# A change to a kernel

A Trainium2 kernel in raw Bass. Each change is traced through the code before it is run; then its result is given, and at the end why.

## The inputs

From the reference program:

~~~python
D_MODEL = 1024
BATCH = 1
SEQ = 1024
DEPTH = 1
DEC_BATCH = 8
DEC_SEQ = 1
PAST_LEN = 8192
PAGE_SIZE = 128
CONV_DIM = D_MODEL // 2
CONV_GROUPS = 8
CONV_WIDTH = 3
N_HEADS = 8
V_HEAD_DIM = (D_MODEL - CONV_DIM) // N_HEADS
QK_NOPE_DIM = 64
QK_ROPE_DIM = 32
Q_RANK = 384
KV_RANK = 256
MIX_DIM = CONV_DIM + N_HEADS * V_HEAD_DIM
IN_DIM = 3 * CONV_DIM + Q_RANK + KV_RANK + QK_ROPE_DIM
D_FF = -(-8 * D_MODEL // 768) * 256
ROPE_THETA = 10000.0
Q_BLOCK = 128
LN_EPS = 1e-5
RMS_EPS = 1e-6
ALPHA = (2 * DEPTH) ** 0.25
BETA = (8 * DEPTH) ** -0.25
SM_SCALE = (QK_NOPE_DIM + QK_ROPE_DIM) ** -0.5
NEG_INF = -1e30
kernel_name = 'hymba_conv_mla_deepnorm_adaln_step'
_drawn_inputs = setup_inputs
def setup_inputs(seed: int = 0) -> dict:
    key = jax.random.key(seed)
    ks = jax.random.split(key, 26)
    f32 = jnp.float32
    n_pages = PAST_LEN // PAGE_SIZE
    n_phys = (5 * DEC_BATCH * n_pages) // 4
    def nrm(k, shape, s):
        return jax.random.normal(k, shape, f32) * s
    page_table = jax.random.permutation(ks[5], n_phys)[:DEC_BATCH * n_pages].reshape(DEC_BATCH, n_pages).astype(jnp.int32)
    return {
        'x_prompt': nrm(ks[0], (BATCH, SEQ, D_MODEL), 1.0),
        'x_sample': nrm(ks[1], (DEC_BATCH, DEC_SEQ, D_MODEL), 1.0),
        'cache_latent': nrm(ks[2], (DEPTH, n_phys, PAGE_SIZE, KV_RANK), 1.0),
        'cache_k_rope': nrm(ks[3], (DEPTH, n_phys, PAGE_SIZE, QK_ROPE_DIM), 1.0),
        'state_conv': nrm(ks[4], (DEPTH, DEC_BATCH, CONV_WIDTH - 1, CONV_DIM), 1.0),
        'page_table': page_table,
        'c_prompt': nrm(ks[6], (BATCH, D_MODEL), 1.0),
        'c_sample': nrm(ks[7], (DEC_BATCH, D_MODEL), 1.0),
        'w_ada': nrm(ks[8], (DEPTH, D_MODEL, 6 * D_MODEL), 0.1 * D_MODEL ** -0.5),
        'b_ada': nrm(ks[9], (DEPTH, 6 * D_MODEL), 0.01),
        'w_in': nrm(ks[10], (DEPTH, D_MODEL, IN_DIM), D_MODEL ** -0.5),
        'conv_w': nrm(ks[11], (DEPTH, CONV_WIDTH, CONV_DIM), CONV_WIDTH ** -0.5),
        'g_q': 1.0 + nrm(ks[12], (DEPTH, Q_RANK), 0.02),
        'g_kv': 1.0 + nrm(ks[13], (DEPTH, KV_RANK), 0.02),
        'w_uq': nrm(ks[14], (DEPTH, Q_RANK, N_HEADS, QK_NOPE_DIM + QK_ROPE_DIM), Q_RANK ** -0.5),
        'w_uk': nrm(ks[15], (DEPTH, KV_RANK, N_HEADS, QK_NOPE_DIM), KV_RANK ** -0.5),
        'w_uv': nrm(ks[16], (DEPTH, KV_RANK, N_HEADS, V_HEAD_DIM), KV_RANK ** -0.5),
        'w_o': nrm(ks[17], (DEPTH, MIX_DIM, D_MODEL), BETA * MIX_DIM ** -0.5),
        'ln1_g': 1.0 + nrm(ks[18], (DEPTH, D_MODEL), 0.02),
        'ln1_b': nrm(ks[19], (DEPTH, D_MODEL), 0.01),
        'w_gate': nrm(ks[20], (DEPTH, D_MODEL, D_FF), D_MODEL ** -0.5),
        'w_up': nrm(ks[21], (DEPTH, D_MODEL, D_FF), D_MODEL ** -0.5),
        'w_down': nrm(ks[22], (DEPTH, D_FF, D_MODEL), BETA * D_FF ** -0.5),
        'ln2_g': 1.0 + nrm(ks[23], (DEPTH, D_MODEL), 0.02),
        'ln2_b': nrm(ks[24], (DEPTH, D_MODEL), 0.01),
    }
def setup_inputs(seed=0):
    import zlib
    import numpy as np
    out = dict(_drawn_inputs(seed))
    spreads = {}
    factors = {'cache_latent': 8.0,
     'cache_k_rope': 8.0,
     'g_q': 8.0,
     'g_kv': 2.703,
     'ln1_g': 2.79,
     'ln1_b': 5.432,
     'ln2_g': 2.904,
     'ln2_b': 5.696}
    for name, (base, spread) in spreads.items():
        noise = np.random.default_rng([zlib.crc32(name.encode()), seed]).standard_normal(out[name].shape)
        drawn = base * np.exp(spread * noise) if base else spread * noise
        out[name] = __import__('jax').numpy.asarray(drawn.astype(out[name].dtype))
    for name, factor in factors.items():
        out[name] = (out[name] * factor).astype(out[name].dtype)
    return out
~~~

## The kernel

This version passes the check below. Parts that the changes do not touch are left out, as marked.

~~~python
from contextlib import ExitStack
import concourse.bass as bass
from concourse import mybir
F32 = mybir.dt.float32
F32R = mybir.dt.float32r
I32 = mybir.dt.int32
U32 = mybir.dt.uint32
ALU = mybir.AluOpType
ACT = mybir.ActivationFunctionType
AX_X = mybir.AxisListType.X
P = 128
D = 1024
KD = D // P
SEQ = 1024
NS = 8
# ... lines 16 to 20 left out
QR, KVR = 384, 256
# ... lines 22 to 24 left out
PAST = 8192
NPG = PAST // PAGE
NAT = QR + KVR + ROPE
# ... lines 28 to 32 left out
class Order:
    def __init__(self, eng, sem, base=0):
        self.eng, self.sem, self.base, self.n = eng, sem, base, 0
# ... lines 36 to 39 left out
    def wait(self):
        self.eng.wait_ge(self.sem, self.base + self.n)
    def then(self, ins):
        self.mark(ins).wait()
def wait(eng, sem, value):
    if not isinstance(value, int) or value > 0:
        eng.wait_ge(sem, value)
class Core:
    def __init__(self, nc, ctx):
        self.nc, self.ctx = nc, ctx
        self.stage_sems = []
        self.ps = ctx.enter_context(nc.psum_tensor("ps", [P, 8, 512], F32))
        self.ident = self.sb("ident", [P, P])
        self.modT = self.sb("modT", [P, 6 * KD, NS + 1])
# ... lines 54 to 56 left out
    def sem(self, name):
        self.stage_sems.append(self.nc.alloc_semaphore(name=name))
        return self.stage_sems[-1]
# ... lines 60 to 65 left out
TOK = 16
NGR = NS * PAST // (P * TOK)
GPS = NGR // NS
# ... lines 69 to 81 stand in the diff
        def sb(name, shape, dt=F32):
            return scope.enter_context(nc.sbuf_tensor(name, shape, dt))
        sem = core.sem
        ps, ident, modT = core.ps, core.ident, core.modT
        ring = sb("ring", [P, RING, TOK * KVR])
        kraw = sb("kr_raw", [P, RING, TOK, ROPE])
# ... lines 88 to 98 left out
        o_all = sb("o_all", [P, 2, GPS, KVR + 1])
# ... lines 100 to 104 left out
        mod_part = sb("mod_part", [P, 2, 512])
        gather4 = sb("gather4", [P, NS + 1])
# ... lines 107 to 113 left out
        bT = sb("bT", [P, 6 * KD])
# ... lines 115 to 132 left out
        m4 = sb("m4", [P, 2, GPS])
        e4 = sb("e4", [P, 2, GPS])
        o_row = sb("o_row", [P, 2, OW])
        lat_s, kr_s, s_new, q32, zk, idx = S["lat_s"], S["kr_s"], S["s_new"], S["q32"], S["zk"], S["idx"]
        TILES_AT, PTURN, PO, SUM, MOD = range(4), 4, 5, 6, 7
# ... lines 138 to 144 stand in the diff
        ada_sum, mod_out, ident_ok, idx_ok = sem("ada_sum"), sem("mod_out"), S["ident_ok"], sem("idx_ok")
        act1, pe1, dve1, out1 = sem("act1"), sem("pe1"), sem("dve1"), sem("out1")
        dve1_order, kn_read = sem("dve1_order"), sem("kn_read")
# ... lines 148 to 154 left out
        w_ada = io["w_ada"][0].rearrange("(k p) n -> p k n", p=P)
# ... lines 156 to 158 left out
        A = {n: i + 1 for i, n in enumerate(["silu_c", "nat_part", "sq_q", "sq_kv", "root"])}
        E = {n: i + 1 for i, n in enumerate(["cT", "bxT", "wukT0", "wukT1", "wukT2", "wukT3", "proj_part", "proj",
                                             "cqT", "latT", "q", "qT", "q_lat", "q_blocks", "k_new"])}
        V = {n: i + 1 for i, n in enumerate(["bxT", "cT", "wukT", "uT", "mean", "cqn", "lat", "kr",
                                             "cqT", "latT", "q", "qT", "q_lat"])}
        SLOTS = NGR + 6
# ... lines 165 to 185 stand in the diff
                sp.dma_start(crow[0:NS, :], io["c_sample"]).then_inc(c_in, 16)
                sp.dma_start(crow[NS:NS + 1, :], io["c_prompt"]).then_inc(c_in, 16)
                sp.dma_start(brow[:], io["b_ada"].rearrange("l (m p) -> (l m) p", p=P)).then_inc(b_in, 16)
                def store(s):
                    if s == NS - 1:
                        sp.wait_ge(merged_last, 1)
                    else:
                        sp.wait_ge(merged, s + 1)
# ... lines 194 to 211 stand in the diff
                sp.wait_ge(o_free[1], 64 * (NS // 2))
            @block.gpsimd
            def _(pool):
                for g in range(PAGE // TOK):
                    pool.dma_start(S["pt"][g::PAGE // TOK, :].rearrange("q (s j) -> q s j", j=GPS),
                                   io["page_table"].rearrange("s (q j) -> q s j", j=GPS)).then_inc(S["pt_in"], 16)
                pool.iota(S["row"][:], [[0, 1]], base=0, channel_multiplier=1).then_inc(S["row_ok"], 1)
# ... lines 219 to 222 left out
                def join(s):
                    pool.wait_ge(e_out, s + 1)
                    pool.wait_ge(o_out, GPS * (s + 1))
                    acc = o_row[:, s % 2, 0:KVR + 1]
                    pool.tensor_scalar(acc, o_all[:, s % 2, 0], e4[:, s % 2, 0:1], None, ALU.mult).then_inc(merging, 1)
                    for f in range(1, GPS):
                        part = o_all[:, s % 2, f]
                        pool.tensor_scalar(part, part, e4[:, s % 2, f:f + 1], None, ALU.mult).then_inc(merging, 1)
                        pool.wait_ge(merging, (2 * GPS - 2) * s + 2 * f)
                        last = pool.tensor_tensor(acc, acc, part, ALU.add)
                        if f < GPS - 1:
# ... lines 234 to 240 stand in the diff
                        pool.wait_ge(weighed, g - RING + 1)
                    ap = idx[:, g:g + 1].bitcast(U32)
                    pool.indirect_dma_start(buffer("group", g), None, lat_rows_d,
                                            bass.IndirectOffsetOnAxis(ap=ap, axis=0),
                                            bounds_check=n_rows - 1).then_inc(lat_in[g % RING], 16)
                    pool.indirect_dma_start(kraw[:, g % RING].rearrange("p i d -> p (i d)"), None, kr_rows_d,
                                            bass.IndirectOffsetOnAxis(ap=ap, axis=0),
                                            bounds_check=n_rows - 1).then_inc(kraw_in[g % RING], 16)
                    if g % GPS == 3 and g > 2 * GPS:
                        join(g // GPS - 2)
                join(NS - 2)
            @block.scalar
            def _(act):
# ... lines 254 to 262 left out
                def row(n):
                    act.wait_ge(ada_sum, n + 1)
                    wait(act, ada_turned, n - 1)
                    act.activation(mod_part[:, n % 2], ps[:, mod_row(n), :], ACT.Copy).then_inc(row_out, 1)
                for n in range(FIRST):
                    row(n)
# ... lines 269 to 271 left out
                act.wait_ge(pe1, E["proj"])
                act.activation(sq[:], ps[0:NS, 3, 0:QR], ACT.Square, accum_out=stat[:, 0:1]).then_inc(act1, 1)
                act.wait_ge(act1, A["sq_q"])
# ... lines 275 to 280 stand in the diff
                        act.wait_ge(weighed, g + 1)
                        act.activation(o_all[:, g // GPS % 2, g % GPS, 0:KVR], ps[:, PO, 0:KVR], ACT.Copy).then_inc(o_out, 1)
                    if chunk_at(t) is not None:
                        row(chunk_at(t))
                    g = t - 2
                    if 0 <= g < NGR:
                        act.wait_ge(mx_out, g + 1)
                        wait(act, p_turned, g)
                        if g % GPS == 0:
                            wait(act, merged, g // GPS - 1)
                        act.activation(p_sb[:].rearrange("p i a n -> p a i n"),
                                       ps[:, SUM, :].rearrange("p (a i n) -> p a i n", a=4, i=4), ACT.Exp,
                                       bias=m4[:, g // GPS % 2, g % GPS:g % GPS + 1], scale=-1.0,
                                       accum_out=o_all[:, g // GPS % 2, g % GPS, KVR:]).then_inc(exp_out, 1)
                    if t % GPS == 3 and t > GPS:
                        s = t // GPS - 1
# ... lines 297 to 300 left out
                    for half in range(2):
                        g = t - 1
                        if 0 <= g < NGR:
# ... lines 304 to 307 left out
                        if half == 0 and 0 <= g < NGR:
# ... lines 309 to 316 left out
            def _(pe):
# ... lines 318 to 329 left out
                for b in range(4):
                    for j in range(4):
                        h, k = 2 * b + j // 2, j % 2
                        last = pe.transpose(ps[0:NOPE, 4 + b, j * P:(j + 1) * P], w_uk[:, k, h * NOPE:(h + 1) * NOPE], ident[:])
# ... lines 334 to 358 stand in the diff
                    modulate(n)
                    if n:
                        turn_mod(n - 1)
                turn_mod(FIRST - 1)
                pe.wait_ge(wn_in, 16)
                pe.wait_ge(dve1, V["uT"])
# ... lines 365 to 368 left out
                    at = 32 * (k % 4)
                    last = pe.matmul(ps[at:at + 32, 4, 0:NAT - QR], uT[:, k, :], w_nat[:, k, QR:], start=k < 4, stop=k >= 4)
                last.then_inc(pe1, 1)
# ... lines 372 to 377 stand in the diff
                last.then_inc(pe1, 1)
                pe.wait_ge(dve1, V["kr"])
                for k in range(KV):
                    last = pe.transpose(ps[:, 4, k * NS:(k + 1) * NS], lat_s[:, k * P:(k + 1) * P], ident[0:NS, 0:NS])
                last.then_inc(pe1, 1)
                pe.wait_ge(wq_in, 16)
                pe.wait_ge(dve1, V["cqT"])
                for k in range(KQ):
                    for b in range(2):
# ... lines 387 to 392 stand in the diff
                last.then_inc(pe1, 1)
                pe.wait_ge(dve1, V["qT"])
                for k in range(KV):
# ... lines 396 to 399 left out
                pe.wait_ge(dve1, V["q_lat"])
                for b in range(4):
                    last = pe.matmul(ps[:, 2, b * P:(b + 1) * P], q_pick[:, b, :], q_lat[:], start=True, stop=True)
                last.then_inc(pe1, 1)
# ... lines 404 to 413 stand in the diff
                            for c in range(4):
                                b = 4 * half + c
                                pe.matmul(ps[32 * c:32 * c + 32, a, :], q32[rows, s, b, :], latT[rows, g % 2, :, b, :],
                                          start=half == 0, stop=False)
                    for a in TILES_AT:
                        rows = slice(32 * a, 32 * a + 32)
                        k_rope = krT[rows, g % 2].rearrange("p i n -> p (i n)")
                        for c in range(4):
                            at = slice(c * P, (c + 1) * P)
# ... lines 423 to 447 left out
                for t in range(NGR + 3):
                    if 0 <= t - 3:
                        weigh(t - 3)
                    if chunk_at(t) is not None:
                        modulate(chunk_at(t))
                    if 0 <= t - 2 < NGR:
                        add_up(t - 2)
                    if 0 <= t - 1 < NGR:
                        score(t - 1)
                    if chunk_at(t) is not None:
                        turn_mod(chunk_at(t))
                    if 0 <= t - 2 < NGR:
                        turn_p(t - 2)
            @block.vector
            def _(dve):
# ... lines 463 to 469 left out
                order.mark(dve.tensor_scalar(S["row"][:], S["row"][:], PAGE // TOK - 1, None, ALU.bitwise_and))
                order.then(dve.tensor_scalar(S["idx"][:], S["pt"][:], PAGE // TOK, None, ALU.mult))
                dve.tensor_tensor(S["idx"][:], S["idx"][:], S["row"][:].to_broadcast([P, NGR]), ALU.add).then_inc(idx_ok, 1)
                dve.wait_ge(ident_ok, 2)
                order.mark(dve.tensor_tensor(gather4[:], ident[:, 0:9], ident[:, 32:41], ALU.add))
                order.then(dve.tensor_tensor(gather_half[:], ident[:, 64:73], ident[:, 96:105], ALU.add))
                dve.tensor_tensor(gather4[:], gather4[:], gather_half[:], ALU.add).then_inc(gather_set, 1)
                dve.wait_ge(pe1, E["bxT"])
                order.mark(dve.tensor_copy(bT[:], ps[:, 3, 128:176]))
                dve.tensor_copy(xT[:].rearrange("p k s -> p (k s)"), ps[:, 3, 256:320]).then_inc(dve1, 1)
                dve.wait_ge(padded, 2)
                dve.tensor_copy(cT[:, :, 0:NS + 1], ps[:, 0, 0:72].rearrange("p (k s) -> p k s", s=9)).then_inc(dve1, 1)
# ... lines 482 to 484 left out
                last.then_inc(dve1, 1)
                order.mark(dve.tensor_copy(q_pick[:].rearrange("p b (a d) -> p b a d", a=4),
                                           ident[:].rearrange("p (b d) -> p b d", b=4).unsqueeze(2).to_broadcast([P, 4, 4, 32])))
                order.mark(dve.tensor_tensor(minus[:], ident[:, 0:32], ident[:, 32:64], ALU.add))
                order.then(dve.tensor_tensor(minus_half[:], ident[:, 64:96], ident[:, 96:128], ALU.add))
                order.then(dve.scalar_tensor_tensor(minus[:], minus[:], -1.0, minus_half[:], ALU.mult, ALU.subtract))
                dve.memset(pT[:], 0.0).then_inc(pT_clear, 1)
                for b in range(2):
                    dve.memset(o_row[:, b], 0.0).then_inc(o_free[b], 64)
                def mod(n):
                    dve.wait_ge(ada_turned, n + 1)
                    bank = 0 if n < FIRST else MOD
                    dve.tensor_tensor(modT[:, n * 4:n * 4 + 4, :], ps[:, bank, 0:36].rearrange("p (m c) -> p m c", c=9),
                                      bT[:, n * 4:n * 4 + 4].unsqueeze(2).to_broadcast([P, 4, 9]), ALU.add).then_inc(mod_out, 1)
                for n in range(FIRST):
                    mod(n)
                dve.wait_ge(mod_out, FIRST)
                order.then(dve.tensor_scalar(modT[:, KD:2 * KD], modT[:, KD:2 * KD], 1.0, None, ALU.add))
                dve.wait_ge(dve1, V["bxT"])
                order.then(dve.tensor_tensor(xT[:], xT[:], modT[:, KD:2 * KD, 0:NS], ALU.mult))
                dve.tensor_tensor(uT[:, :, 0:NS], xT[:], modT[:, 0:KD, 0:NS], ALU.add).then_inc(dve1, 1)
                dve.wait_ge(act1, A["sq_kv"])
                dve.wait_ge(small_in, 48)
                order.mark(dve.tensor_scalar(stat[:, 2:3], stat[:, 0:1], 1.0 / QR, RMS_EPS, ALU.mult, ALU.add))
                dve.tensor_scalar(stat[:, 3:4], stat[:, 1:2], 1.0 / KVR, RMS_EPS, ALU.mult, ALU.add).then_inc(dve1, 1)
                dve.wait_ge(act1, A["root"])
                order.then(dve.reciprocal(stat[:, 4:6], stat[:, 4:6]))
                dve.scalar_tensor_tensor(cqn[:], ps[0:NS, 3, 0:QR], stat[:, 4:5], g_q[:], ALU.mult, ALU.mult).then_inc(dve1, 1)
                dve.scalar_tensor_tensor(lat_s[:], ps[0:NS, 4, 0:KVR], stat[:, 5:6], g_kv[:], ALU.mult, ALU.mult).then_inc(dve1, 1)
# ... lines 514 to 519 left out
                order.mark(dve.tensor_tensor(kr_s[:, 0:16], t1[:, 0], t2[:, 0], ALU.subtract))
                dve.tensor_tensor(kr_s[:, 16:32], t1[:, 1], t2[:, 1], ALU.add).then_inc(dve1, 1)
                dve.wait_ge(dve1, V["kr"])
                order.wait()
                dve.wait_ge(pe1, E["cqT"])
                dve.tensor_copy(cqT[:].rearrange("p k s -> p (k s)"), ps[:, 5, 0:KQ * NS]).then_inc(dve1, 1)
                dve.wait_ge(pe1, E["latT"])
                dve.tensor_copy(new_latT[:].rearrange("p k s -> p (k s)"), ps[:, 4, 0:KV * NS]).then_inc(dve1, 1)
# ... lines 528 to 533 left out
                cosb, sinb = (x.unsqueeze(1).to_broadcast([NS, H, 16]) for x in (cos, sin))
# ... lines 535 to 539 left out
                dve.tensor_tensor(q[:, :, NOPE + 16:], t1[:], t2[:], ALU.add).then_inc(dve1, 1)
                dve.wait_ge(dve1, V["q"])
                dve.wait_ge(pe1, E["qT"])
                dve.tensor_copy(qT[:].rearrange("p h s -> p (h s)"), ps[0:HD, 5, 0:H * NS]).then_inc(dve1, 1)
# ... lines 544 to 547 left out
                dve.tensor_copy(q_lat[:], ps[:, 6, 0:P]).then_inc(dve1, 1)
                dve.wait_ge(pe1, E["q_blocks"])
                for k in range(KV):
                    src = ps[:, 2, :].rearrange("p (b k h s) -> p k s b h", b=4, k=KV, h=H)[:, k]
# ... lines 552 to 557 stand in the diff
                                  rows_of(g)[:, at].rearrange("p i d -> p (i d)"))
                for t in range(SLOTS):
                    if t < NGR:
                        dve.wait_ge(lat_in[t % RING], 16 * (t // RING + 1))
# ... lines 562 to 565 left out
                    if 0 <= g < NGR:
                        dve.wait_ge(summed, g + 1)
                        if g % GPS == 0:
                            wait(dve, e_out, g // GPS - 1)
                        dve.tensor_reduce(m4[:, g // GPS % 2, g % GPS:g % GPS + 1], ps[:, SUM, :], AX_X, ALU.min).then_inc(mx_out, 1)
                    if t < NGR:
                        turn_rows(t, 2)
                        turn_rows(t, 3)
                        dve.wait_ge(kraw_in[t % RING], 16 * (t // RING + 1))
                        dve.transpose(krT[:, t % 2].rearrange("p i n -> p (i n)"),
                                      kraw[:, t % RING].rearrange("p i d -> p (i d)")).then_inc(turned, 1)
                    if chunk_at(t) is not None:
                        mod(chunk_at(t))
                    if t == 1:
                        order.mark(dve.tensor_copy(kn[:, :, 0:NOPE], ps[0:NS, MOD, :].rearrange("p (h d) -> p h d", d=NOPE)))
                        order.then(dve.tensor_copy(kn[:, :, NOPE:], kr_s[:].unsqueeze(1).to_broadcast([NS, H, ROPE])))
                        order.then(dve.tensor_tensor(prod, q[:], kn, ALU.mult))
                        dve.tensor_reduce(s_new[:], prod, AX_X, ALU.add).then_inc(kn_read, 1)
                    if t % GPS == 2 and t > GPS:
                        s = t // GPS - 1
# ... lines 586 to 592 stand in the diff
                step = Order(dve, last_order)
                dve.wait_ge(e_out, NS)
                dve.wait_ge(o_out, NGR)
                step.then(dve.tensor_scalar(final, parts[:, 0], e4[:, (NS - 1) % 2, 0:1], None, ALU.mult))
                for f in range(1, GPS):
                    last = dve.scalar_tensor_tensor(final, parts[:, f], e4[:, (NS - 1) % 2, f:f + 1], final, ALU.mult, ALU.add)
                    if f < GPS - 1:
                        step.then(last)
                last.then_inc(merged_last, 1)
class DecodeJoin:
    def __init__(self, core, scope, S):
        self.core, self.lat_s, self.s_new, self.last_stored = core, S["lat_s"], S["s_new"], S["last_stored"]
# ... lines 605 to 614 left out
    def fetch(self, eng, io):
        eng.wait_ge(self.last_stored, 64)
        for s in range(NS):
            eng.dma_start(self.rows[s * H:(s + 1) * H], io["o_scratch"][s].rearrange("f h w -> h f w")).then_inc(self.rows_in, 16)
        for h in range(H):
            eng.dma_start(self.lat_rows[h::H, :], self.lat_s[:]).then_inc(self.rows_in, 16)
            eng.dma_start(self.s_rows[h::H, :], self.s_new[:, h:h + 1]).then_inc(self.rows_in, 16)
    def weigh(self, dve):
# ... lines 623 to 632 left out
        for f in range(PARTS):
            order.then(dve.scalar_tensor_tensor(fin[:], self.rows[:, f, 0:KVR + 1], e_all[:, f:f + 1], fin[:], ALU.mult, ALU.add))
# ... lines 635 to 639 left out
    def turn(self, pe, bank):
        pe.wait_ge(self.normed, 1)
        for k in range(KV):
            last = pe.transpose(self.core.ps[:, bank, k * 64:(k + 1) * 64], self.fin[:, k * P:(k + 1) * P],
                                self.core.ident[0:64, 0:64])
        last.then_inc(self.turned, 1)
    def copy_turned(self, dve, bank):
        dve.wait_ge(self.turned, 1)
        dve.tensor_copy(self.oT[:].rearrange("p k s h -> p (k s h)"), self.core.ps[:, bank, 0:KV * 64]).then_inc(self.oT_out, 1)
    def value(self, pe, bank):
        pe.wait_ge(self.oT_out, 1)
        for h in range(H):
            for k in range(KV):
                last = pe.matmul(self.core.ps[0:VD, bank, h * NS:(h + 1) * NS], self.w_uv[:, k, h * VD:(h + 1) * VD],
                                 self.oT[:, k, :, h], start=k == 0, stop=k == KV - 1)
        last.then_inc(self.valued, 1)
    def copy_values(self, dve, bank):
        dve.wait_ge(self.valued, 1)
        for odd in range(2):
            src = self.core.ps[0:VD, bank, 0:H * NS].rearrange("p (k o s) -> p k o s", o=2, s=NS)[:, :, odd, :]
# ... lines 660 to 662 left out
def phase_input(core, io, M):
    nc = core.nc
    ps, ident, modT, U, Mc = core.ps, core.ident, core.modT, M["U"], M["Mc"]
    sem = core.sem
    NT = SEQ // P
    HALF = KD // 2
    with ExitStack() as scope:
# ... lines 670 to 675 left out
        first = over(("x_nat", [P, 2, D], F32), ("wn_raw", [P, 2, NAT], F32), ("u32", [P, 512], F32))
        (w_uv,) = over(("w_uv_s", [P, KV, H * VD], F32))
        whl_odd, raw = over(("wc_odd", [P, 2, KD, P], F32R), ("wc_raw", [P, 2, HALF, P], F32))
        x_nat, wn_raw, u32 = first
# ... lines 680 to 701 left out
        stored = [sem("nb_stored0"), sem("nb_stored1")]
# ... lines 703 to 719 left out
        def wait_read(eng, u):
            n, c = u // 3, u % 3
            if n % 3 < 2:
                eng.wait_ge(read, 6 * (n // 3) + 3 * (n % 3) + c + 1)
            else:
                eng.wait_ge(gated, 3 * (n // 3) + c + 1)
        with nc.Block() as block:
            @block.sync
            def _(sp):
# ... lines 729 to 757 left out
                for t in range(NT):
                    sp.wait_ge(normed, t + 1)
                    sp.dma_start(lat_d[t], cn[:, t % 2, QR:QR + KVR]).then_inc(stored[t % 2], 16)
                    sp.dma_start(kr_d[t], cn[:, t % 2, QR + KVR:]).then_inc(stored[t % 2], 16)
# ... lines 762 to 771 left out
                for s in stored:
                    sp.wait_ge(s, 16 * NT)
            @block.tensor
            def _(pe):
# ... lines 776 to 794 left out
                def project(t):
                    pe.wait_ge(u_lo, 2 * t + 2)
                    wait(pe, normed, t - 1)
                    for b, at in ((0, slice(0, QR)), (1, slice(QR, NAT))):
# ... lines 799 to 846 left out
            def token_cols(t):
                return slice(t * P, (t + 1) * P)
            @block.scalar
            def _(act):
# ... lines 851 to 898 left out
                for n in range(NC):
# ... lines 900 to 902 left out
                    if n == 0:
                        for s in stored:
                            act.wait_ge(s, 16 * NT)
                    if n % 3 == 0:
                        for c, (t0, tn) in enumerate(CH):
# ... lines 908 to 911 left out
                    if n % 3 == 2:
                        for c, (t0, tn) in enumerate(CH):
# ... lines 914 to 924 left out
            def _(dve):
                order = Order(dve, order_s)
                usorder = Order(dve, us_order)
                def modulate(t, h):
                    n = 2 * t + h
                    x = ps[:, XB + h, :].rearrange("p (k n) -> p k n", n=P)
                    at = u32[:].rearrange("p (k n) -> p k n", n=P)
                    scale, shift = (modT[:, f * KD + 4 * h:f * KD + 4 * h + 4, NS:NS + 1].to_broadcast([P, 4, P]) for f in (1, 0))
                    dve.wait_ge(x_turned, n + 1)
                    wait(dve, u_lo, n)
                    dve.tensor_tensor(at, x, scale, ALU.mult).then_inc(x_scaled, 1)
                    dve.wait_ge(x_scaled, n + 1)
                    dve.tensor_tensor(at, at, shift, ALU.add).then_inc(x_32, 1)
# ... lines 938 to 955 left out
                modulate(0, 0)
                low_w(0)
                modulate(0, 1)
# ... lines 959 to 976 left out
                for t in range(NT):
# ... lines 978 to 983 left out
                    dve.tensor_scalar(st[:, 3:4], st[:, 1:2], 1.0 / KVR, RMS_EPS, ALU.mult, ALU.add).then_inc(mean, 1)
                    order.mark(dve.tensor_copy(kin[:], ps[:, b + 1, KVR:KVR + ROPE]))
                    if t >= 2:
                        dve.wait_ge(turned, t - 1)
                        dve.wait_ge(stored[t % 2], 32 * (t // 2))
# ... lines 989 to 1048 left out
def phase_prompt_attention(core, io, M):
    nc = core.nc
    ps, ident = core.ps, core.ident
    sem = core.sem
    cqT, latT, krT, Ma = M["cqT"], M["latT"], M["krT"], M["Ma"]
    NT = SEQ // P
    SLOT3 = 3
    with ExitStack() as scope:
# ... lines 1057 to 1060 left out
        V = sb("V", [P, SLOT3, NT, P], F32R)
# ... lines 1062 to 1112 left out
        def count(item):
            kind, i, c, bank = item
# ... lines 1115 to 1117 left out
        with nc.Block() as block:
# ... lines 1119 to 1142 left out
            def _(pool):
# ... lines 1144 to 1149 left out
                def rotary(item):
                    kind, g, c, bank = item
                    tok = slice(c * 512, (c + 1) * 512)
                    pool.wait_ge(r_out, count(item))
                    pool.tensor_tensor(r1[NOPE:HD], r1[NOPE:HD], r2[NOPE:HD], ALU.add).then_inc(r_sum, 1)
# ... lines 1155 to 1169 left out
            def _(act):
# ... lines 1171 to 1180 left out
                def item_hi(item):
                    kind, i, c, bank = item
                    act.wait_ge(proj, INDEX[item] + 1)
                    tok = slice(c * 512, (c + 1) * 512)
                    if kind == "q":
                        act.activation(QT[0:NOPE, 0, tok], ps[0:NOPE, bank, :], ACT.Copy, scale=-SM).then_inc(q_hi, 1)
# ... lines 1187 to 1195 left out
                def rotary_hi(item):
                    kind, g, c, bank = item
# ... lines 1198 to 1249 left out
            def _(pe):
                last_in = {}
                def project(item):
                    kind, i, c, bank = item
# ... lines 1254 to 1342 left out
            def _(dve):
# ... lines 1344 to 1350 left out
                def item_lo(item):
                    kind, i, c, bank = item
                    tok = slice(c * 512, (c + 1) * 512)
                    if kind == "q":
# ... lines 1355 to 1358 left out
                        dve.tensor_tensor(r2[NOPE:HD], ps[HD:P, bank, :], trig[HD:P, tok], ALU.mult).then_inc(r_out, 1)
# ... lines 1360 to 1388 left out
                def out(k):
# ... lines 1390 to 1392 left out
                    dve.tensor_tensor(o_sum, ps[0:VD, OUT, 0:2 * P], o_low, ALU.add).then_inc(o_summed, 1)
# ... lines 1394 to 1428 left out
class Norm:
    def __init__(self, core, sb, name, x_rows, g, b, banks, buffers, pool_cols):
        self.core, self.banks, self.x_rows = core, banks, x_rows
# ... lines 1432 to 1435 left out
        self.g = sb(name + "_g", [P, D])
# ... lines 1437 to 1446 left out
    def load_gb(self, eng):
        eng.dma_start(self.g[:], self.g_d.partition_broadcast(P)).then_inc(self.gb_in, 16)
        eng.dma_start(self.b[:], self.b_d.partition_broadcast(P)).then_inc(self.gb_in, 16)
    def load_x(self, eng, t):
        rows = TILES[t][1]
        wait(eng, self.summed, t - self.nb + 1)
        eng.dma_start(self.x[0:rows, t % self.nb], self.x_rows(t)).then_inc(self.x_in[t % self.nb], 16)
# ... lines 1454 to 1461 left out
    def stats(self, dve, t, freed=None):
# ... lines 1463 to 1469 left out
        dve.scalar_tensor_tensor(y, self.x[0:rows, s], ALPHA,
                                 self.core.ps[0:rows, b:b + 2, :].rearrange("p b n -> p (b n)"),
                                 ALU.mult, ALU.add).then_inc(self.summed, 1)
# ... lines 1473 to 1479 left out
        dve.tensor_scalar(mv[:, 2:3], mv[:, 1:2], LN_EPS, None, ALU.add).then_inc(self.var, 1)
# ... lines 1481 to 1495 left out
    def sum(self, dve, t, freed):
# ... lines 1497 to 1501 left out
        dve.scalar_tensor_tensor(self.y[0:rows, s], self.x[0:rows, s], ALPHA,
                                 self.core.ps[0:rows, b:b + 2, :].rearrange("p b n -> p (b n)"),
                                 ALU.mult, ALU.add).then_inc(self.summed, 1)
    def moments(self, dve, t):
# ... lines 1506 to 1514 left out
        dve.tensor_scalar(mv[:, 2:3], mv[:, 1:2], LN_EPS, None, ALU.add).then_inc(self.var, 1)
    def affine(self, eng, t, on_pool, cols=None, first=0):
# ... lines 1517 to 1520 left out
        if t == first:
            eng.wait_ge(self.gb_in, 32)
        eng.wait_ge(self.normed, t + 1)
        eng.tensor_tensor(y, y, self.g[0:rows, cols], ALU.mult).then_inc(scaled, 1)
        eng.wait_ge(scaled, t - first + 1)
        eng.tensor_tensor(y, y, self.b[0:rows, cols], ALU.add).then_inc(done, 1)
    def wait_done(self, eng, t):
        eng.wait_ge(self.done, t + 1)
        if self.pool_cols < D:
            eng.wait_ge(self.done_dve, t + 1)
def phase_output_ffn(core, io, M):
    nc = core.nc
    ps, ident, modT = core.ps, core.ident, core.modT
    sem = core.sem
# ... lines 1535 to 1537 left out
    with ExitStack() as outer:
# ... lines 1539 to 1574 left out
        z_gated, zs_gated, stored = sem("z2_gated"), sem("z2_gated_s"), [sem(f"y_stored{j}") for j in range(3)]
# ... lines 1576 to 1599 left out
        def freed(dve, t):
            if t >= 3:
                dve.wait_ge(stored[t % 3], 16 * (t // 3))
        with nc.Block() as block:
            @block.sync
            def _(sp):
# ... lines 1606 to 1652 left out
                for t in range(9):
# ... lines 1654 to 1657 left out
                    sp.dma_start(dst, norm.y[0:rows, t % 3]).then_inc(stored[t % 3], 16)
                    if t + 3 < 9:
                        norm.load_x(sp, t + 3)
                for j in range(3):
                    sp.wait_ge(stored[j], 48)
# ... lines 1663 to 1805 left out
            def _(act):
# ... lines 1807 to 1848 left out
                def gate_z(c):
                    t0, tn = CH[c]
                    n = min(tn, SEQ - t0)
                    for m in range(KD):
                        act.wait_ge(added, LAST * 24 + 8 * c + m + 1)
                        act.activation(acc[:, m, t0:t0 + n], acc[:, m, t0:t0 + n], ACT.Copy,
                                       scale=modT[:, 5 * KD + m, NS:NS + 1]).then_inc(z_gated, 1)
# ... lines 1856 to 1861 left out
                for c, (t0, tn) in enumerate(CH):
                    for m in range(KD):
# ... lines 1864 to 1872 left out
                        act.activation(y_at(c)[:, m, 0:now], ps[:, n % 2, 0:now], ACT.Copy,
                                       scale=modT[:, 2 * KD + m, NS:NS + 1]).then_inc(gated, 1)
# ... lines 1875 to 1923 left out
            def _(dve):
                order, order_u = Order(dve, us_order), Order(dve, u_order)
                def event(what, t):
# ... lines 1927 to 1929 left out
                    elif t < 8:
                        for h in range(2):
                            dve.wait_ge(back, 2 * t + h + 1)
                            order_u.then(dve.tensor_tensor(four(t, h), four(t, h), factor(4, h), ALU.mult))
                            dve.tensor_tensor(four(t, h), four(t, h), factor(3, h), ALU.add).then_inc(u_32, 1)
# ... lines 1935 to 1965 left out
                def add(base, q):
# ... lines 1967 to 1971 left out
                    dve.tensor_tensor(at, ps[:, 4 + q % 4, 0:tn], at, ALU.add).then_inc(added, 1)
# ... lines 1973 to 2044 left out
                dve.tensor_tensor(acc[:, :, SEQ:], acc[:, :, SEQ:], modT[:, 5 * KD:, 0:NS], ALU.mult).then_inc(zs_gated, 1)
# ... lines 2046 to 2052 left out
def build(nc, io):
    with ExitStack() as ctx:
        core = Core(nc, ctx)
        io["o_scratch"] = nc.dram_tensor("o_scratch", [NS, PARTS, H, OW], F32, kind="Internal").ap()
        new_token = dict(lat_s=core.sb("lat_s", [NS, KVR]), s_new=core.sb("s_new", [NS, H]),
                         last_stored=core.lasting_sem("last_stored"))
        decode_scope = ExitStack()
        with decode_scope:
            def sb(name, shape, dt=F32):
                return decode_scope.enter_context(nc.sbuf_tensor(name, shape, dt))
            S = dict(new_token, kr_s=sb("kr_s", [NS, ROPE]),
# ... lines 2064 to 2069 left out
def prompt(core, io, new_token):
# ... lines 2071 to 2074 left out
    M = dict(Mc=Mc, Ma=Ma, Xh=(Mc, Ma), X=lambda hl, k: (Mc, Ma)[k // KC][:, hl, k % KC, :],
# ... lines 2076 to 2078 left out
    with ExitStack() as scope:
# ... lines 2080 to 2082 left out
        with ExitStack() as inner:
            M["U"] = inner.enter_context(nc.sbuf_tensor("U", [P, 2, KD, TT], F32R))
            M["stateT"] = inner.enter_context(nc.sbuf_tensor("stateT", [P, KC, NS, 2], F32))
            M["convT"] = inner.enter_context(nc.sbuf_tensor("convT", [P, KC, 3], F32))
# ... lines 2087 to 2115 left out
    arrays, io = {}, {}
    for name, a in given.items():
        arrays[f"in_{name}"] = a
        io[name] = nc.dram_tensor(f"in_{name}", a.shape, mybir.dt.from_np(a.dtype), kind="ExternalInput").ap()
    for name, shape in _OUTS:
        io[name] = nc.dram_tensor(f"out_{name}", shape, F32, kind="ExternalOutput").ap()
# ... lines 2122 to 2124 left out
~~~

## The check

Each version is built for the chip and then run in the instruction-level simulator with its race detector on. The run must end, and the outputs must be finite and agree with the reference within bounds. A version can fail by a data race, a semaphore race, a deadlock, NaN or inf, wrong values, a read of memory that it has not written, or a refusal by the build. The simulator fills memory that was never written with NaN and refuses most reads of bytes that still belong to an earlier tile.

## Change 1, to the kernel above

~~~diff
--- before.py
+++ after.py
@@ -69,13 +69,12 @@
 PARTS = 4
 OW = KVR + 2
 RING = 6
-FIRST, LATER = 4, 8
-LOADS = [("chunk", n) for n in range(FIRST)]
-for _g in range(NGR):
-    LOADS.append(("group", _g))
-    if _g % 3 == 2 and _g // 3 < LATER:
-        LOADS.append(("chunk", FIRST + _g // 3))
-PLACE = {item: u for u, item in enumerate(LOADS)}
+FIRST, IN_CHAIN, LATER = 4, 3, 5
+CHUNKS = FIRST + IN_CHAIN + LATER
+SLOT_OF = {("chunk", n): n if n < RING else 1 for n in range(CHUNKS)}
+GROUP_SLOTS = [0, 2, 3, 4, 5] + [0, 2, 1, 3, 4, 5] * (NGR // RING)
+SLOT_OF.update({("group", g): GROUP_SLOTS[g] for g in range(NGR)})
+IN_SLOT = [[item for kind in ("chunk", "group") for item in SLOT_OF if item[0] == kind and SLOT_OF[item] == r] for r in range(RING)]
 def phase_sample(core, io, S):
     nc = core.nc
     with ExitStack() as scope:
@@ -138,7 +137,7 @@
         c_in, b_in, x_in, wn_in, wq_in, small_in = (sem(n) for n in (
             "c_in", "b_in", "x_in", "w_nat_in", "w_uq_in", "small_in"))
         wk_in = sem("w_uk_in")
-        ada_in = [sem(f"ada_in{j}") for j in range(FIRST)]
+        ada_in = [sem(f"ada_in{j}") for j in range(RING)]
         lat_in = [sem(f"lat_in{j}") for j in range(RING)]
         kraw_in = [sem(f"kraw_in{j}") for j in range(RING)]
         row_out, ada_turned, padded, gather_set = sem("row_out"), sem("ada_turned"), sem("padded"), sem("gather_set")
@@ -165,21 +164,24 @@
         def row_of(s):
             return o_row[:, s % 2]
         def buffer(kind, n):
-            return ring[:, PLACE[kind, n] % RING]
+            return ring[:, SLOT_OF[kind, n]]
         def chunk(n):
             return buffer("chunk", n).rearrange("p (k c) -> p k c", c=512)
         def rows_of(g):
             return buffer("group", g).rearrange("p (i d) -> p i d", d=KVR)
         def wait_free(eng, kind, n):
-            u = PLACE[kind, n]
-            if u >= RING:
-                used, m = LOADS[u - RING]
+            held = IN_SLOT[SLOT_OF[kind, n]]
+            at = held.index((kind, n))
+            if at:
+                used, m = held[at - 1]
                 eng.wait_ge(ada_sum if used == "chunk" else weighed, m + 1)
+        def wait_chunk(eng, n):
+            eng.wait_ge(ada_in[SLOT_OF["chunk", n]], 16 * (IN_SLOT[SLOT_OF["chunk", n]].index(("chunk", n)) + 1))
         def chunk_at(t):
-            n = FIRST + (t - 5) // 3
-            return n if t >= 5 and t % 3 == 2 and n < FIRST + LATER else None
+            n = FIRST + IN_CHAIN + t - 2
+            return n if t >= 2 and n < CHUNKS else None
         def mod_row(n):
-            return 1 + n % 2 if n < FIRST else MOD
+            return 1 + n % 2 if n < FIRST + IN_CHAIN else MOD
         with nc.Block() as block:
             @block.sync
             def _(sp):
@@ -194,18 +196,13 @@
                     stored_at = S["last_stored"] if s == NS - 1 else o_free[s % 2]
                     for j in range(PARTS):
                         sp.dma_start(io["o_scratch"][s, j], row_of(s)[32 * j:32 * j + H, :]).then_inc(stored_at, 16)
-                stored = 0
-                for n in range(FIRST + LATER):
-                    while n >= FIRST and 3 * (n - FIRST) + 1 > GPS * stored + 9:
-                        store(stored)
-                        stored += 1
-                    if n == FIRST:
-                        sp.wait_ge(dve1, V["kr"])
-                        sp.dma_start(io["new_latent_sample"].rearrange("l b s r -> (l b s) r"), lat_s[:]).then_inc(out1, 16)
-                        sp.dma_start(io["new_k_rope_sample"].rearrange("l b s r -> (l b s) r"), kr_s[:]).then_inc(out1, 16)
+                for n in range(CHUNKS):
                     wait_free(sp, "chunk", n)
-                    sp.dma_start(chunk(n), w_ada[:, :, n * 512:(n + 1) * 512]).then_inc(ada_in[n % FIRST], 16)
-                for s in range(stored, NS):
+                    sp.dma_start(chunk(n), w_ada[:, :, n * 512:(n + 1) * 512]).then_inc(ada_in[SLOT_OF["chunk", n]], 16)
+                sp.wait_ge(dve1, V["kr"])
+                sp.dma_start(io["new_latent_sample"].rearrange("l b s r -> (l b s) r"), lat_s[:]).then_inc(out1, 16)
+                sp.dma_start(io["new_k_rope_sample"].rearrange("l b s r -> (l b s) r"), kr_s[:]).then_inc(out1, 16)
+                for s in range(NS):
                     store(s)
                 sp.wait_ge(out1, 32)
                 sp.wait_ge(o_free[0], 64 * (NS // 2 + 1))
@@ -234,7 +231,7 @@
                             last.then_inc(merging, 1)
                     last.then_inc(merged, 1)
                 pool.wait_ge(idx_ok, 1)
-                pool.wait_ge(ada_in[2], 16)
+                wait_chunk(pool, FIRST)
                 for g in range(NGR):
                     wait_free(pool, "group", g)
                     if g >= RING:
@@ -275,6 +272,8 @@
                 act.activation(sq[:, 0:KVR], ps[0:NS, 4, 0:KVR], ACT.Square, accum_out=stat[:, 1:2]).then_inc(act1, 1)
                 act.wait_ge(dve1, V["mean"])
                 act.activation(stat[:, 4:6], stat[:, 2:4], ACT.Sqrt).then_inc(act1, 1)
+                for n in range(FIRST, FIRST + IN_CHAIN):
+                    row(n)
                 for t in range(SLOTS):
                     g = t - 3
                     if 0 <= g < NGR:
@@ -334,25 +333,27 @@
                     last.then_inc(pe1, 1)
                 pe.wait_ge(dve1, V["cT"])
                 def modulate(n):
-                    pe.wait_ge(ada_in[n % FIRST], 16 * (n // FIRST + 1))
-                    if n < FIRST:
+                    wait_chunk(pe, n)
+                    if n < FIRST + IN_CHAIN:
                         wait(pe, row_out, n - 1)
                     else:
                         pe.wait_ge(mod_out, n)
-                    if n == FIRST:
+                    if n == FIRST + IN_CHAIN:
                         pe.wait_ge(kn_read, 1)
                     for k in range(KD):
                         at = 32 * (k % 4)
                         last = pe.matmul(ps[at:at + 32, mod_row(n), :], cT[:, k, :], chunk(n)[:, k, :], start=k < 4, stop=k >= 4)
                     last.then_inc(ada_sum, 1)
                 def turn_mod(n):
-                    bank = 0 if n < FIRST else MOD
+                    bank = 0 if n < FIRST + IN_CHAIN else MOD
+                    first = max(n - FIRST, 0) * 36 if n < FIRST + IN_CHAIN else 0
                     pe.wait_ge(row_out, n + 1)
-                    wait(pe, mod_out, n)
+                    if n <= FIRST or n >= FIRST + IN_CHAIN:
+                        wait(pe, mod_out, n)
                     if n == 0:
                         pe.wait_ge(gather_set, 1)
                     for m in range(4):
-                        last = pe.matmul(ps[:, bank, m * 9:m * 9 + 9], mod_part[:, n % 2, m * P:(m + 1) * P], gather4[:],
+                        last = pe.matmul(ps[:, bank, first + m * 9:first + m * 9 + 9], mod_part[:, n % 2, m * P:(m + 1) * P], gather4[:],
                                          start=True, stop=True)
                     last.then_inc(ada_turned, 1)
                 for n in range(FIRST):
@@ -372,6 +373,8 @@
                 pe.wait_ge(act1, A["nat_part"])
                 pe.matmul(ps[0:NS, 3, 0:QR], gather4[:, 0:NS], nat_part[:, 0:QR], start=True, stop=True)
                 pe.matmul(ps[0:NS, 4, 0:NAT - QR], gather4[:, 0:NS], nat_part[:, QR:], start=True, stop=True).then_inc(pe1, 1)
+                modulate(FIRST)
+                modulate(FIRST + 1)
                 pe.wait_ge(dve1, V["cqn"])
                 for k in range(KQ):
                     last = pe.transpose(ps[:, 5, k * NS:(k + 1) * NS], cqn[:, k * P:(k + 1) * P], ident[0:NS, 0:NS])
@@ -387,6 +390,9 @@
                         last = pe.matmul(ps[32 * b:32 * b + NS, 6, 0:384], cqT[:, k, :], w_uq[:, k, b * 384:(b + 1) * 384],
                                          start=k == 0, stop=k == KQ - 1)
                 last.then_inc(pe1, 1)
+                turn_mod(FIRST)
+                turn_mod(FIRST + 1)
+                modulate(FIRST + 2)
                 pe.wait_ge(dve1, V["q"])
                 for h in range(H):
                     last = pe.transpose(ps[0:HD, 5, h * NS:(h + 1) * NS], q[:, h, :], ident[0:NS, 0:NS])
@@ -404,10 +410,13 @@
                 for k in range(KV):
                     last = pe.matmul(ps[0:NS, MOD, :], new_latT[:, k, :], w_uk[:, k, :], start=k == 0, stop=k == KV - 1)
                 last.then_inc(pe1, 1)
+                turn_mod(FIRST + 2)
                 def score(g):
                     s = g // GPS
                     pe.wait_ge(turned, g + 1)
                     wait(pe, s_out, 2 * g)
+                    if g == 0:
+                        pe.wait_ge(mod_out, FIRST + IN_CHAIN)
                     for half in range(2):
                         for a in TILES_AT:
                             rows = slice(32 * a, 32 * a + 32)
@@ -552,6 +561,10 @@
                     order.mark(dve.tensor_copy(q32[:, :, 4 * k:4 * k + 4, 0:H], src))
                 order.wait()
                 dve.wait_ge(pe1, E["k_new"])
+                dve.wait_ge(ada_turned, FIRST + IN_CHAIN)
+                at = slice(4 * FIRST, 4 * (FIRST + IN_CHAIN))
+                dve.tensor_tensor(modT[:, at, :], ps[:, 0, 0:36 * IN_CHAIN].rearrange("p (m c) -> p m c", c=9),
+                                  bT[:, at].unsqueeze(2).to_broadcast([P, 4 * IN_CHAIN, 9]), ALU.add).then_inc(mod_out, IN_CHAIN)
                 def turn_rows(g, c):
                     at = slice(4 * c, 4 * c + 4)
                     dve.transpose(latT[:, g % 2, at].rearrange("p i b n -> p (i b n)"),
@@ -586,7 +599,7 @@
                         dve.wait_ge(o_free[s % 2], 64 * (s // 2 + 1))
                         dve.wait_ge(mx_out, GPS * (s + 1))
                         dve.tensor_reduce(o_row[:, s % 2, KVR + 1:], m4[:, s % 2], AX_X, ALU.min).then_inc(top_out, 1)
-                dve.wait_ge(mod_out, FIRST + LATER)
+                dve.wait_ge(mod_out, CHUNKS)
                 order.mark(dve.tensor_scalar(modT[:, 2 * KD:3 * KD], modT[:, 2 * KD:3 * KD], 1.0, None, ALU.add))
                 order.then(dve.tensor_scalar(modT[:, 4 * KD:], modT[:, 4 * KD:], 1.0, None, ALU.add))
                 final, parts = row_of(NS - 1)[:, 0:KVR + 1], o_all[:, (NS - 1) % 2]
~~~

### Trace

1. The diff, hunk by hunk.
- Constants: `LOADS`/`PLACE` become `SLOT_OF`, `GROUP_SLOTS`, `IN_SLOT`. FIRST=4, IN_CHAIN=3, LATER=5, CHUNKS=12.
- `ada_in`: six semaphores, indexed by slot.
- Helpers: `buffer`, `wait_free`, `wait_chunk`, `chunk_at`, `mod_row`.
- SP: chunk loads are no longer interleaved with stores; the `dve1` wait and the two output DMAs come after the chunks.
- Pool: its start gate becomes chunk 4.
- Act: rows 4, 5, 6 go before the loop.
- PE: `modulate` and `turn_mod` get new banks, columns and waits; chunks 4, 5, 6 are placed in the projection chain; `score(0)` waits on `mod_out`.
- DVE: one batched add for chunks 4 to 6 with `mod_out` += 3; the final wait becomes CHUNKS.

2. Slot map. NGR = 65536/2048 = 32 and GPS = 4. `GROUP_SLOTS` has 5+30 = 35 entries, enough for 32. Chunks 0..5 take slots 0..5, and chunks 6..11 take slot 1. Groups 0..4 take 0,2,3,4,5; groups 5..10 take 0,2,1,3,4,5; then the pattern repeats. `IN_SLOT[1]` is chunks 1,6,7,8,9,10,11, then groups 7,13,19,25,31. Every slot's chunks precede its groups in time.

3. Is a slot overwritten while in use? g0 waits `ada_sum`≥1, g1≥3, g2≥4, g3≥5, g4≥6. Chunk 6 waits ≥2, chunk 7 ≥7, chunk 11 ≥11. g7 waits ≥12. g5 waits `weighed`≥1, g6≥2, g8≥3, g31 (slot 1, after g25) ≥26. Each is the previous holder's last matmul, since `last.then_inc(ada_sum, 1)` sits on the eighth matmul, and the Trainium skill's tensor-engine page states that matmuls complete in program order. From g8 on (slot 1 from g13), the holder is always g-6.

4. Do the group semaphores still match? `lat_in[g % RING]` and `kraw_in` are indexed by g, not by slot. The wait `weighed, g - RING + 1` stays before both DMAs, so g and g+6 are never in flight on one semaphore. `ada_in[1]` serves seven chunks with targets 16,32,...,112. Chunk 6 is issued only after chunk 1 was consumed, chunk 7 only after chunk 6, and so on. Two DMAs never fill one count.

5. Banks of `modulate` in the chain. `mod_row(4)`=1, 5→2, 6→1. modulate(4) waits `row_out`≥3 (row 2 read), modulate(5) ≥4 (row 3 read), modulate(6) ≥5 (row 4 read). Bank 2 is next written by the `q_pick` matmuls; turn_mod(5) has already waited `row_out`≥6. Bank 1 is next written by score(0), after turn_mod(6) waited `row_out`≥7. The printed chain otherwise uses banks 0, 3, 4, 5, 6 and 7. The lines at 365-368 and 396-399 are left out and not guessed at.

6. `mod_part` reuse: row(4) waits `ada_turned`≥3, row(5)≥4, row(6)≥5, row(7)≥6. Each means that turn n-2 has read the same half.

7. Bank 0 columns. `first` is 0, 36, 72 for n=4,5,6, and 0 for n<4. turn_mod(4) waits `mod_out`≥4, so DVE has read chunk 3. Turns 5 and 6 write disjoint columns with no DVE read between, since DVE first waits `ada_turned`≥7. Does `start=True` destroy earlier columns? It clears bits over the bank, not data, as the Trainium skill's PSUM page says; every group is a single matmul, so nothing is left to accumulate. The batched read covers 0:108 = 12×9, against `modT[:, 16:28]` and `bT[:, 16:28]`. Shapes agree and every column was written. It has one PSUM input and one SBUF input, and an SBUF output, which is legal for VectorE.

8. Can score(0) overwrite bank 0 first? `pe.wait_ge(mod_out, FIRST + IN_CHAIN)` demands 7, reached only by 4+3. That closes the bank race. Before the `then_inc(mod_out, IN_CHAIN)`, the count is 4, and no wait for 5 or 6 exists to be met early.

9. Deadlock in the chain? PE: proj, modulate 4 and 5 (slots 4 and 5, loaded with no wait), cqn transposes, q, turn 4, turn 5, modulate 6. Act: squares, `root`, rows 4, 5, 6. `root` needs DVE's `mean`, which needs `sq_kv`; both come before. Row(5) needs `ada_turned`≥4, already reached. Row(6) needs turn 4 and `ada_sum`≥7. turn_mod(6) follows k_new, and DVE's batched add waits after `E["k_new"]`. PE reaches turn_mod(6) on DVE results that precede that add, so no cycle arises.

10. Loop chunks: t=2→7, 3→8, 4→9, 5→10, 6→11, t=7→none. At t=2 PE runs modulate(7) after `mod_out`≥7 and `kn_read`≥1 (DVE t=1), so bank 7 no longer holds k_new. Next come add_up(0), score(1) and turn_mod(7). Act row(7) needs `ada_sum`≥8 and stands before the exp, so it does not wait for `mx_out`. DVE reaches mod(7) after the t=2 turns. At t=3 modulate(8) waits `mod_out`≥8, given by DVE at t=2 from PE's turn at t=2. At t=6 modulate(11) waits ≥11, given by DVE at t=5. DVE's `mod` takes bank MOD for n≥7, and `turn_mod` agrees.

11. Does group 7 stall everything? Pool blocks at g=7 until PE t=6. PE at t=6 needs at most group 5 turned; DVE at t=6 needs group 6, issued before g7. Chunk 11's load needs `ada_sum`≥11 from t=5. Pool then proceeds; DVE t=7 gets its rows.

12. SP's new order. Chunk 11 is issued once PE finished its t=5 modulate; then `dve1`≥kr is long met, and `lat_s`, `kr_s` are complete. store(0) needs join(0), run at Pool g=11. The first DVE wait on that store is s=2 at t=14, for `o_free[0]`≥128. Group 11 needs `weighed`≥6, given at PE t=8, so store(0) can happen well before. The removed early stores were not needed for an earlier wait.

13. What did the removed `dve1`≥kr wait before chunk 4 protect? Chunks 4 and 5 now enter slots 4 and 5 unguarded. Earlier, groups 0 and 1 entered those slots with no ring wait, only `idx_ok` and `ada_in[2]`. `ring` is its own allocation; whether a left-out name views it is not visible. If the unseen `kn`/`prod` storage were `mod_part`, then row(7) still follows `kn_read` and turn_mod(6) precedes DVE's batched add, so that reuse would stay ordered.

14. Final: DVE waits `mod_out`≥12 = 4+3+5 before the +1 updates on `modT` 16:24 and from 32 on. Column totals 12×4 = 48 = 6·KD. Two more semaphores are allocated; the total cannot be formed.

15. Weighing. No printed line gives a fault. The riskiest new access is the unguarded stacking of chunks 4 to 6 in bank 0 ahead of score(0), closed by `pe.wait_ge(mod_out, FIRST + IN_CHAIN)` and `dve.wait_ge(ada_turned, FIRST + IN_CHAIN)`. What risk remains lies in left-out lines using banks 1 or 2 or viewing the ring. The version is expected to pass.

Verdict before the run: it passes the check (chance of passing: 86 in 100).

### Result

The version passed the check. It also gave the right result on a Trainium2 chip.

## Why change 1 passed

A near version failed with a data race:

~~~text
PsumBankConflict: PSUM bank conflict (core 0): PE WRITE(ps) and the earlier Activation READ(ps) both use PSUM bank 2, partitions 0-31, and nothing orders them: the earlier instruction is Activation instruction #19 and engine PE is only synchronized with Activation instructions through #18.
Prior Instruction I-506 : ACT Activation wait:S[ada_turned]>=4 out=[dt.float32@mod_part_set+512:[[1024, 128], [1, 512]]] in=[dt.float32@ps_set+1024:[[4096, 128], [1, 512]], 0, 1, 0] func=ActivationFunctionType.Copy  update:S[row_out]++1
[cut]
~~~

From that version to this one (the hunks that bear on the fault; 2 others are left out):

~~~diff
--- before.py
+++ after.py
@@ -347,10 +347,12 @@
                 def turn_mod(n):
                     bank = 0 if n < FIRST + IN_CHAIN else MOD
+                    first = max(n - FIRST, 0) * 36 if n < FIRST + IN_CHAIN else 0
                     pe.wait_ge(row_out, n + 1)
-                    wait(pe, mod_out, n)
+                    if n <= FIRST or n >= FIRST + IN_CHAIN:
+                        wait(pe, mod_out, n)
                     if n == 0:
                         pe.wait_ge(gather_set, 1)
                     for m in range(4):
-                        last = pe.matmul(ps[:, bank, m * 9:m * 9 + 9], mod_part[:, n % 2, m * P:(m + 1) * P], gather4[:],
+                        last = pe.matmul(ps[:, bank, first + m * 9:first + m * 9 + 9], mod_part[:, n % 2, m * P:(m + 1) * P], gather4[:],
                                          start=True, stop=True)
                     last.then_inc(ada_turned, 1)
@@ -389,4 +391,6 @@
                                          start=k == 0, stop=k == KQ - 1)
                 last.then_inc(pe1, 1)
+                turn_mod(FIRST)
+                turn_mod(FIRST + 1)
                 modulate(FIRST + 2)
                 pe.wait_ge(dve1, V["q"])
@@ -407,10 +411,11 @@
                     last = pe.matmul(ps[0:NS, MOD, :], new_latT[:, k, :], w_uk[:, k, :], start=k == 0, stop=k == KV - 1)
                 last.then_inc(pe1, 1)
-                for n in range(FIRST, FIRST + IN_CHAIN):
-                    turn_mod(n)
+                turn_mod(FIRST + 2)
                 def score(g):
                     s = g // GPS
                     pe.wait_ge(turned, g + 1)
                     wait(pe, s_out, 2 * g)
+                    if g == 0:
+                        pe.wait_ge(mod_out, FIRST + IN_CHAIN)
                     for half in range(2):
                         for a in TILES_AT:
@@ -557,6 +562,8 @@
                 order.wait()
                 dve.wait_ge(pe1, E["k_new"])
-                for n in range(FIRST, FIRST + IN_CHAIN):
-                    mod(n)
+                dve.wait_ge(ada_turned, FIRST + IN_CHAIN)
+                at = slice(4 * FIRST, 4 * (FIRST + IN_CHAIN))
+                dve.tensor_tensor(modT[:, at, :], ps[:, 0, 0:36 * IN_CHAIN].rearrange("p (m c) -> p m c", c=9),
+                                  bT[:, at].unsqueeze(2).to_broadcast([P, 4 * IN_CHAIN, 9]), ALU.add).then_inc(mod_out, IN_CHAIN)
                 def turn_rows(g, c):
                     at = slice(4 * c, 4 * c + 4)
~~~

The easiest place to break is bank 2 between `row(5)` on Activation and the `q_pick` matmuls on PE. `mod_row(5)` is 1 + 5 % 2 = 2, and the `q_pick` matmuls write `ps[:, 2, ...]`.

The message's reader fits `row(5)`: its wait is `ada_turned`>=4 (n-1), it reads at element 1024 (2 × 512) and writes the odd half of `mod_part`. In the near version the last printed PE wait on `row_out` before `q_pick` was that of `modulate(6)`, for 5. It covers `row(4)`, likely the message's #18, but not #19. `turn_mod(5)`, which waits for 6, came only after `k_new`. The PE writer is not named; `q_pick` is likely.

Now `turn_mod(FIRST + 1)` stands before `modulate(FIRST + 2)`, so `pe.wait_ge(row_out, n + 1)` demands 6 first. With the old `mod_out` wait it would have blocked: DVE adds chunk 4 only after `E["k_new"]`. Hence the relaxed condition, columns at 0, 36 and 72, and one add over 108 columns, held before `score(0)` by `mod_out` 7.

The rule comes from the message; the Trainium skill's PSUM page also tells kernels to guard by bank and quadrant.

The trace in hindsight. The forecast was right. Step 5 decided it: it finds that bank 2 is next written by `q_pick` and that turn_mod(5) has by then waited `row_out`≥6, exactly the order the near version lacked. Steps 7 and 8 close the bank 0 columns and `score(0)`; step 9 closes the possible cycle. Step 15 names bank 0 as the riskiest access, while the near run broke on bank 2, which step 5 had already closed. Step 5 set aside left-out lines and step 13 guessed at storage of `kn` and `prod`; the pass, in the simulator and in the chip's right result, shows no fault from either.

To carry over. When a bank's evacuation is moved into a chain of matmuls on another engine, find the next PE write to that same bank and check that PE has already waited for that very read's count, not the previous one. If the fix moves a consumer earlier, check its other waits against where their increments come.
